# A change to a kernel

A Trainium2 kernel in Tile. Each change is traced through the code before it is run; then its result is given, and at the end why.

## The inputs

From the reference program:

~~~python
D_MODEL = 1024
BATCH = 1
SEQ = 2048
DEPTH = 1
MIX_WIDTH = D_MODEL
ATTN_HEAD_DIM = 64
ATTN_WIDTH = MIX_WIDTH // 2
ATTN_HEADS = ATTN_WIDTH // ATTN_HEAD_DIM
ATTN_KV_HEADS = ATTN_HEADS // 4
ATTN_KV_WIDTH = ATTN_KV_HEADS * ATTN_HEAD_DIM
WINDOW = 128
ATTN_BLOCK = 128
HGRN_KEY_DIM = 128
HGRN_WIDTH = MIX_WIDTH - ATTN_WIDTH
HGRN_HEADS = HGRN_WIDTH // HGRN_KEY_DIM
HGRN_VAL_DIM = HGRN_WIDTH // HGRN_HEADS
HGRN_KEY_WIDTH = HGRN_HEADS * HGRN_KEY_DIM
CHUNK = 64
IN_SPLITS = (ATTN_WIDTH, ATTN_KV_WIDTH, ATTN_KV_WIDTH, HGRN_KEY_WIDTH, HGRN_KEY_WIDTH, HGRN_WIDTH, HGRN_WIDTH)
IN_COLS = sum(IN_SPLITS)
IN_OFFSETS = tuple(int(s) for s in np.cumsum(IN_SPLITS)[:-1])
D_FF = ((8 * D_MODEL) // 3 + 255) // 256 * 256
CONV_WIDTH = 3
N_MOD = 6
EPS = 1e-6
kernel_name = "hymba_style_swa_sink_hgrn2_convffn_adaln"
_drawn_inputs = setup_inputs
def setup_inputs(seed: int = 0) -> dict:
    key = jax.random.key(seed)
    ks = jax.random.split(key, 18)
    f32 = jnp.float32
    def normal(k, shape, scale):
        return jax.random.normal(k, shape, f32) * scale
    def gain(k, shape):
        return 1.0 + 0.05 * jax.random.normal(k, shape, f32)
    return {
        "x": normal(ks[0], (BATCH, SEQ, D_MODEL), 1.0),
        "c": normal(ks[1], (BATCH, D_MODEL), 1.0),
        "ada_w": normal(ks[2], (DEPTH, D_MODEL, N_MOD * D_MODEL), 0.5 * D_MODEL ** -0.5),
        "ada_b": normal(ks[3], (DEPTH, N_MOD * D_MODEL), 0.02),
        "mix_norm_g": gain(ks[4], (DEPTH, D_MODEL)),
        "w_in": normal(ks[5], (DEPTH, D_MODEL, IN_COLS), D_MODEL ** -0.5),
        "b_in": normal(ks[6], (DEPTH, IN_COLS), 0.02),
        "attn_sinks": normal(ks[7], (DEPTH, ATTN_HEADS), 0.5),
        "attn_out_g": gain(ks[8], (DEPTH, ATTN_WIDTH)),
        "hgrn_lb_logits": normal(ks[9], (DEPTH + 1, HGRN_KEY_WIDTH), 0.5),
        "hgrn_out_g": gain(ks[10], (DEPTH, HGRN_WIDTH)),
        "w_out": normal(ks[11], (DEPTH, MIX_WIDTH, D_MODEL), MIX_WIDTH ** -0.5),
        "ffn_norm_g": gain(ks[12], (DEPTH, D_MODEL)),
        "w_up": normal(ks[13], (DEPTH, D_MODEL, 2 * D_FF), D_MODEL ** -0.5),
        "conv_w": normal(ks[14], (DEPTH, CONV_WIDTH, D_FF), CONV_WIDTH ** -0.5),
        "conv_b": normal(ks[15], (DEPTH, D_FF), 0.02),
        "w_down": normal(ks[16], (DEPTH, D_FF, D_MODEL), D_FF ** -0.5),
        "final_norm_g": gain(ks[17], (D_MODEL,)),
    }
def setup_inputs(seed=0):
    import zlib
    import numpy as np
    out = dict(_drawn_inputs(seed))
    spreads = {}
    factors = {'mix_norm_g': 4.266,
     'b_in': 4.078,
     'attn_sinks': 200.0,
     'attn_out_g': 25.741,
     'hgrn_lb_logits': 8.0,
     'hgrn_out_g': 7.74,
     'ffn_norm_g': 4.108,
     'conv_b': 26.143}
    for name, (base, spread) in spreads.items():
        noise = np.random.default_rng([zlib.crc32(name.encode()), seed]).standard_normal(out[name].shape)
        drawn = base * np.exp(spread * noise) if base else spread * noise
        out[name] = __import__('jax').numpy.asarray(drawn.astype(out[name].dtype))
    for name, factor in factors.items():
        out[name] = (out[name] * factor).astype(out[name].dtype)
    return out
~~~

## The kernel

This version passes the check below. Parts that the changes do not touch are left out, as marked.

~~~python
from contextlib import ExitStack
import concourse.bass as bass
import concourse.tile as tile
from concourse import mybir
from concourse.masks import make_identity
from concourse._compat import with_exitstack
F32 = mybir.dt.float32
F32R = mybir.dt.float32r
I32 = mybir.dt.int32
U32 = mybir.dt.uint32
AF = mybir.ActivationFunctionType
ALU = mybir.AluOpType
# ... lines 13 to 15 left out
P = 128
D = 1024
KT = D // P
KH = KT // 2
# ... lines 20 to 22 left out
GT = 512
NG = T // GT
BPG = GT // P
# ... lines 26 to 30 left out
class InOrder:
    def __init__(self, tc, engine):
        self.tc, self.engine, self.pinned = tc, engine, False
    def __getattr__(self, name):
        fn = getattr(self.engine, name)
# ... lines 36 to 42 left out
def kernel_body(ctx, tc, x, c, ada_w, ada_b, mix_norm_g, w_in, b_in, attn_sinks, attn_out_g,
# ... lines 44 to 46 left out
    V, S, G, TE, SY = (InOrder(tc, e) for e in (nc.vector, nc.scalar, nc.gpsimd, nc.tensor, nc.sync))
    def pin(on, *engines):
        for e in engines:
            e.pinned = on
    x_v, out_v = x[0], out[0]
    ada_v = ada_w[0].rearrange("(k p) n -> p k n", p=P)
# ... lines 53 to 56 left out
    const = ctx.enter_context(tc.tile_pool(name="const", bufs=1))
# ... lines 58 to 68 left out
    def bank(name, tag):
        return psp.tile([P, 512], F32, tag=tag, bufs=BANKS[tag], name=name)
# ... lines 71 to 75 left out
    wp = early.enter_context(tc.tile_pool(name="wp", bufs=3))
    def w_tiles(shape, nm):
        return (wp.tile(shape, F32R, tag="whi", name=f"{nm}h"), wp.tile(shape, F32R, tag="wlo", name=f"{nm}l"))
    def w_raw(shape, nm):
        return wp.tile(shape, F32, tag="wraw", bufs=4, name=f"{nm}r")
    ident = const.tile([P, P], F32, name="ident")
# ... lines 82 to 91 left out
        for nm, src, n, view in specs:
# ... lines 93 to 101 left out
    def col(nm, i=0, n=1):
        o = names[nm] + i
        return cols[:, o:o + n]
    modc = const.tile([P, 48], F32, name="modc")
    abm = const.tile([P, 4, KT], F32, name="abm")
    def mod_sums(eng, raw, ns, times=True):
# ... lines 108 to 111 left out
    def mod_col(ps, raw, n, by=None):
# ... lines 113 to 117 left out
        V.scalar_tensor_tensor(out=abm[:, slot, ks_], in0=modc[:, scale0 + k0:scale0 + k0 + n], scalar=1.0,
                               in1=col(gname, k0, n), op0=ALU.add, op1=ALU.mult)
        V.tensor_copy(out=abm[:, slot + 1, ks_], in_=modc[:, shift0 + k0:shift0 + k0 + n])
    def rstd_of(pool, ss, n, width, nm):
        v = pool.tile([P, n], F32, tag="rs_v", bufs=4, name=f"rv_{nm}")
        G.tensor_scalar(out=v, in0=ss, scalar1=1.0 / width, scalar2=EPS, op0=ALU.mult, op1=ALU.add)
        r = pool.tile([P, n], F32, tag="rs_r", bufs=4, name=f"rr_{nm}")
        G.tensor_tensor(out=r, in0=v, in1=mhalf[:, 0:n], op=ALU.pow)
        return r
    def split(src, hi, lo, hi_eng=None, lo_eng=None):
        if hi_eng is V:
            V.tensor_copy(out=hi, in_=src)
        else:
            S.activation(hi, src, AF.Copy)
        (lo_eng or V).tensor_tensor(out=lo, in0=src, in1=hi.bitcast(F32), op=ALU.subtract)
# ... lines 133 to 137 left out
        V.tensor_tensor(out=ss[:, 0:1], in0=ss[:, 0:1], in1=ss[:, 1:2], op=ALU.add)
        return rstd_of(pool, ss[:, 0:1], 1, D, nm)
    def modulate_k(pool, xn, slot, k, hhi, hlo, nm, tag, bufs, ps, hi_eng=None):
        for b in range(BPG):
            TE.transpose(ps[:, b * P:(b + 1) * P], xn[b][k // 4][:, k % 4 * P:(k % 4 + 1) * P], ident)
        hf = pool.tile([P, GT], F32, tag=tag, bufs=bufs, name=f"hf_{nm}_{k}")
        S.activation(hf, ps, AF.Identity, scale=abm[:, slot, k:k + 1], bias=abm[:, slot + 1, k:k + 1])
        split(hf, hhi[:, k, :], hlo[:, k, :], hi_eng)
    def mm3(ps, lh, ll, rh, rl, first, last):
        TE.matmul(ps, lhsT=lh, rhs=rh, start=first, stop=False)
        TE.matmul(ps, lhsT=lh, rhs=rl, start=False, stop=False)
        TE.matmul(ps, lhsT=ll, rhs=rh, start=False, stop=last)
    def t_block(pool, i, nm):
        return (pool.tile([P, KH, GT], F32R, tag=f"T{i}h", name=f"{nm}h"),
                pool.tile([P, KH, GT], F32R, tag=f"T{i}l", name=f"{nm}l"))
    def load_wout(pool, nh, kh):
        w = t_block(pool, 3 + 2 * nh + kh, f"wo{nh}{kh}")
        for q in range(2):
            k0 = kh * KH + 2 * q
            r = w_raw([P, 2, 512], f"wor{nh}{kh}{q}")
# ... lines 158 to 169 stand in the diff
            TE.matmul(ps[:, i:i + 1], lhsT=to[:, i, :], rhs=ones[:, 0:1], start=True, stop=True)
        V.tensor_tensor(out=modc[:, t:t + 4], in0=ps[:, 0:4], in1=col("ada_b", t, 4), op=ALU.add)
    def store_gate(i, row):
        gp = bank(f"gate_t{i}", "tp")
        t = 16 + 24 * i
        TE.transpose(gp[0:8, 0:P], modc[:, t:t + 8], ident)
        V.tensor_copy(out=row, in_=gp[0:8, 0:P])
        SY.dma_start(out=mod_d[8 * i:8 * i + 8, :], in_=row)
    with ExitStack() as mx:
        hp_ = mx.enter_context(tc.tile_pool(name="hp", bufs=1))
        m1 = mx.enter_context(tc.tile_pool(name="m1", bufs=1))
        setup = ExitStack()
        su = setup.enter_context(tc.tile_pool(name="su", bufs=1))
        pin(True, V, S, G, TE, SY)
        rA = su.tile([P, P], F32, name="rA")
        rc = su.tile([KT, P], F32, name="rc")
        SY.dma_start(out=rc, in_=rows_of(c[0]))
# ... lines 187 to 193 left out
        cond = const.tile([P, KT], F32, name="cond")
        S.activation(cond, psC[:, 0:KT], AF.Sigmoid)
        V.tensor_tensor(out=cond, in0=psC[:, 0:KT], in1=cond, op=ALU.mult)
# ... lines 197 to 205 left out
                    xi[0] = mt.tile([P, 2, D], F32, tag="i_tok", bufs=1, name=f"x_{b}")
# ... lines 207 to 223 left out
        V.tensor_copy(out=cols[:, 0:nA], in_=psA[:, 0:nA])
        abg = su.tile([P, KT], F32, name="abg")
        V.scalar_tensor_tensor(out=abg, in0=col("ada_b", KT, KT), scalar=1.0, in1=col("mix_g", 0, KT), op0=ALU.add,
                               op1=ALU.mult)
# ... lines 228 to 234 left out
            return (hp_.tile([P, KT, GT], F32R, tag="hhi", name=f"hhi_{nm}"),
                    hp_.tile([P, KT, GT], F32R, tag="hlo", name=f"hlo_{nm}"))
        def low(nm):
            return G if nm.split("_", 1)[1] in ['v_0', 'k_0', 'hq_0', 'hg_2'] else V
        def load_w(c0, nm):
# ... lines 240 to 244 left out
        def load_wi(pp, nm):
            c0 = 1792 + pp * 256
            ws = []
# ... lines 248 to 254 left out
        def load_wq(pp, nm):
            ws = [w_tiles([P, KT, P], f"{nm}_{jj}") for jj in range(2)]
            for q in range(2):
                kq = slice(4 * q, 4 * q + 4)
                r = w_raw([P, 4, 2, P], f"{nm}_{q}")
                for kvg in range(2):
                    c0 = kvg * 256 + pp * P
                    SY.dma_start(out=r[:, :, kvg, :], in_=win_v[:, kq, c0:c0 + P])
                for jj in range(2):
                    wh, wl = (t[:, kq, :].rearrange("p k (g e) -> p k g e", g=2) for t in ws[jj])
                    split(r[:, :, :, jj * 64:(jj + 1) * 64], wh, wl, lo_eng=low(nm))
            return ws
        units = []
        for g in range(NG):
            def add(key, fn, a):
                units.append(((g,) + key, fn, a, f"w{g}_" + "_".join(str(e) for e in key)))
            if g > 0:
                for h in range(2):
# ... lines 273 to 287 stand in the diff
        loaded = []
        def weights(*key, ahead=2):
            n = index[key]
            while len(loaded) < min(n + 1 + ahead, len(units)):
                _, fn, a, nm = units[len(loaded)]
                loaded.append(fn(a, nm))
            w = loaded[n]
            return w
        first_cols = [768, 896, 1280, 1408, 1024]
        w0r, w0 = [], []
        for i in range(len(first_cols)):
            w0r.append(w_raw([P, KT, P], f"w0_{i}") if i < 4 else su.tile([P, KT, P], F32, name=f"w0_{i}r"))
            w0.append((su.tile([P, KT, P], F32R, name=f"w0h_{i}"), su.tile([P, KT, P], F32R, name=f"w0l_{i}")))
        def load_w0(kh):
            kq = slice(kh * KH, (kh + 1) * KH)
# ... lines 303 to 309 left out
        ps0 = [bank(f"ps0_{i}", t) for i, t in zip(range(len(first_cols)), ("mm", "mm", "mm", "hg", "hg", "at"))]
# ... lines 311 to 335 left out
        def first_h(k):
            hf = su.tile([P, GT], F32, tag="ln", bufs=3, name=f"hf_h0_{k}")
# ... lines 338 to 416 left out
        SY.dma_start(out=sink, in_=attn_sinks[0].partition_broadcast(P))
        nsink = m1.tile([P, 8], F32, name="nsink")
        V.tensor_scalar(out=nsink, in0=sink, scalar1=-1.0, scalar2=None, op0=ALU.mult)
        bi_bc = m1.tile([P, 512], F32, name="bi_bc")
        SY.dma_start(out=bi_bc, in_=b_in[0, 1792:2304].partition_broadcast(P))
        ip = su.tile([P, P], I32, name="ip")
        G.iota(ip, pattern=[[0, P]], base=0, channel_multiplier=1)
        it = su.tile([P, P], I32, name="it")
        G.iota(it, pattern=[[1, P]], base=0, channel_multiplier=0)
        ix = su.tile([P, P], I32, name="ix")
        V.tensor_tensor(out=ix, in0=ip, in1=it, op=ALU.bitwise_xor)
        fx = su.tile([P, P], F32, name="fx")
        V.tensor_copy(out=fx, in_=ix)
        fp = su.tile([P, P], F32, name="fp")
        V.tensor_copy(out=fp, in_=ip)
        ft = su.tile([P, P], F32, name="ft")
        V.tensor_copy(out=ft, in_=it)
        mc_q = m1.tile([P, P], U32, name="mc_q")
        V.tensor_tensor(out=mc_q, in0=ft, in1=fp, op=ALU.is_le)
        mc_s = m1.tile([P, P], F32, name="mc_s")
        V.tensor_tensor(out=mc_s, in0=fp, in1=ft, op=ALU.is_le)
        mp_s = m1.tile([P, P], F32, name="mp_s")
        V.tensor_tensor(out=mp_s, in0=fp, in1=ft, op=ALU.is_gt)
        up_s = su.tile([P, P], F32, name="up_s")
        V.tensor_tensor(out=up_s, in0=ft, in1=fp, op=ALU.is_gt)
# ... lines 442 to 445 left out
        V.tensor_single_scalar(out=ix, in_=ip, scalar=1, op=ALU.bitwise_and)
        V.tensor_copy(out=odd, in_=ix)
        V.tensor_scalar(out=even, in0=odd, scalar1=-1.0, scalar2=1.0, op0=ALU.mult, op1=ALU.add)
# ... lines 449 to 463 left out
        V.tensor_copy(out=diag, in_=ident)
        ones_r = m1.tile([P, P], F32R, name="ones_r")
        V.tensor_copy(out=ones_r, in_=ones[:, 0:1].broadcast_to([P, P]))
        def bc4(m):
            return m.unsqueeze(1).broadcast_to([P, 4, P])
        setup.close()
        mt2 = mx.enter_context(tc.tile_pool(name="mt2", bufs=2, reuse_waits="tile"))
        qa = mx.enter_context(tc.tile_pool(name="qa", bufs=1, reuse_waits="tile"))
        kd = [qa.tile([P, P + GT], F32R, name=f"kd{e}") for e in range(2)]
        kl = [qa.tile([P, P + GT], F32R, name=f"kl{e}") for e in range(2)]
        for t in kd:
            V.tensor_copy(out=t[:, 0:P], in_=ones[:, 0:1].broadcast_to([P, P]))
        for e in range(2):
            hp, op = slice(e * 64, e * 64 + 64), slice(64 - e * 64, 128 - e * 64)
            V.tensor_scalar(out=kl[e][op, :], in0=mc_s[op, 0:1].broadcast_to([64, P + GT]), scalar1=0.0, scalar2=None,
                            op0=ALU.mult)
            V.tensor_copy(out=kl[e][hp, 0:P], in_=ones[hp, 0:1].broadcast_to([64, P]))
        hgp = ExitStack()
# ... lines 482 to 528 stand in the diff
                    for e in range(2):
                        hp = slice(e * 64, e * 64 + 64)
                        V.tensor_copy(out=kl[e][hp, 0:P], in_=kl[e][hp, GT:GT + P])
                for e in range(2):
                    hp = slice(e * 64, e * 64 + 64)
                    for rows in (hp, slice(64 - e * 64, 128 - e * 64)):
                        S.activation(kd[e][rows, P:], ps[hp, :], AF.Identity, bias=col("b_in", 4)[hp, :])
                for e in range(2):
# ... lines 537 to 567 stand in the diff
                    b, kvg = divmod(u, 2)
                    gb = g * BPG + b
                    bs = slice(b * P, (b + 1) * P)
                    hp = slice(kvg * 64, kvg * 64 + 64)
                    nm = f"{gb}_{kvg}"
                    comb = mt2.tile([P, 4, P], F32, tag="comb", bufs=3, name=f"comb_{nm}")
                    if gb == 0:
                        V.memset(comb, NEG)
                    for jp in range(2):
                        ps = bank(f"sc_{nm}_{jp}", "hg").rearrange("p (j n) -> p j n", j=2)
                        for j in range(2):
                            q = qT[2 * jp + j][kvg]
                            ws = slice(b * P, (b + 2) * P)
                            TE.matmul(ps[:, j, :], lhsT=q[:, bs], rhs=kd[kvg][:, ws], start=True, stop=False)
                            TE.matmul(ps[:, j, :], lhsT=q[:, bs], rhs=kl[kvg][:, ws], start=False, stop=True)
# ... lines 583 to 599 left out
                def values(u):
                    b, kvg = divmod(u, 2)
                    gb = g * BPG + b
                    hp = slice(kvg * 64, kvg * 64 + 64)
# ... lines 604 to 609 left out
                    pc = mt2.tile([P, 4, P], F32, tag="pc", name=f"pc_{nm}")
                    V.tensor_tensor(out=pc, in0=pst, in1=bc4(mc_s), op=ALU.mult)
                    if gb > 0:
                        pp_ = mt2.tile([P, 4, P], F32, tag="pp", name=f"pp_{nm}")
# ... lines 614 to 621 left out
                        osbs[b] = mt2.tile([P, 8, 64], F32, tag="osb", name=f"osb_{gb}")
                    V.tensor_tensor(out=osbs[b][:, hs, :], in0=ops,
                                    in1=st_[u][:, 4, :].unsqueeze(2).broadcast_to([P, 4, 64]), op=ALU.mult)
                def finish(b):
                    gb = g * BPG + b
                    osf = osbs[b].rearrange("p h e -> p (h e)")
                    mo = mt2.tile([P, 4, P], F32, tag="mo", name=f"mo_{gb}")
                    ss = mt2.tile([P, 1], F32, tag="ss", bufs=4, name=f"ssa_{gb}")
                    S.activation(mo.rearrange("p a b -> p (a b)"), osf, AF.Square, accum_out=ss)
                    r = rstd_of(mt2, ss, 1, 512, f"a{gb}")
                    V.tensor_scalar(out=osf, in0=osf, scalar1=r, scalar2=None, op0=ALU.mult)
                    pst = bank(f"att_t{gb}", "at")
                    for k in range(4):
                        TE.transpose(pst[:, k * P:(k + 1) * P], osf[:, k * P:(k + 1) * P], ident)
                    V.tensor_tensor(out=mo, in0=pst.rearrange("p (a b) -> p a b", a=4),
                                    in1=col("ag", 0, 4).unsqueeze(2).broadcast_to([P, 4, P]), op=ALU.mult)
                    SY.dma_start(out=mix_d[g][:, b, 0:4, :], in_=mo)
                n = 2 * BPG
                scores(0)
                scores(1)
                for u in range(n):
# ... lines 643 to 648 stand in the diff
                v_prev[0] = v_tok[:, BPG - 1, :]
            qs, ks, fs, ats, on, kts, tots = {}, {}, {}, {}, {}, {}, {}
            def gate_mul(pool, ps, bcol, tag, bufs, nm):
                a = pool.tile([P, GT], F32, tag=tag, bufs=bufs, name=f"a_{nm}")
                S.activation(a, ps, AF.Identity, bias=bcol)
                sg = mt2.tile([P, GT], F32, tag="sg", bufs=2, name=f"s_{nm}")
                S.activation(sg, ps, AF.Sigmoid, bias=bcol)
                G.tensor_tensor(out=a, in0=a, in1=sg, op=ALU.mult)
                return a
            def hg_q(h, ps):
                qs[h] = gate_mul(mt, ps, col("b_in", 6 + h), "q", 4, f"q{g}_{h}")
            def hg_f(h, ps):
                f = mt.tile([P, GT], F32, tag="f", name=f"f_{g}_{h}")
                S.activation(f, ps, AF.Sigmoid, bias=col("b_in", 10 + h))
                V.tensor_scalar(out=f, in0=f, scalar1=omc[:, h:h + 1], scalar2=lbc[:, h:h + 1], op0=ALU.mult,
                                op1=ALU.add)
# ... lines 665 to 674 stand in the diff
                        cs = slice(cc * P, (cc + 1) * P)
                        TE.matmul(ps[:, cs], lhsT=ks[h][:, cs], rhs=qs[h][:, cs], start=True, stop=True)
                    return ps.rearrange("p (a b) -> p a b", a=4)
                def sums(h, hi, lo, label):
                    n = hi.shape[1]
                    ps = bank(f"lv_{g}_{h}_{label}", "hg")[:, 0:n]
# ... lines 681 to 726 stand in the diff
                        q, k, at = qs[h], ks[h], ats[h]
                        nm = f"{g}_{h}"
                        if w <= 16:
                            ps = full(h, w)
                        else:
                            ps = bank(f"lv_{nm}_{w}", "hg").rearrange("p (a b) -> p a b", a=4)
                            for cc in range(4):
                                for s0 in range(0, P, 2 * w):
                                    a0 = cc * P + s0
                                    TE.matmul(ps[s0:s0 + w, cc, s0 + w:s0 + 2 * w], lhsT=k[:, a0:a0 + w],
                                              rhs=q[:, a0 + w:a0 + 2 * w], start=True, stop=True)
                        scaled(h, w)
                        if w <= 16:
                            V.copy_predicated(at, bc4(lev[w]), ps)
                        else:
# ... lines 742 to 759 stand in the diff
                        cs = slice(cc * P, (cc + 1) * P)
# ... lines 761 to 766 stand in the diff
                    nm = f"{g}_{h}"
                    hc = slice(h * P, (h + 1) * P)
                    ups = bank(f"U_{nm}", "hg").rearrange("p (a b) -> p a b", a=4)
                    for cc in range(4):
                        TE.matmul(ups[:, cc, :], lhsT=kts[h][:, cc, :], rhs=i_tok[:, cc, hc], start=True, stop=True)
                    mid = mt.tile([P, 3, P], F32, tag="mid", name=f"mid_{nm}")
                    car = m1.tile([P, P], F32, tag=f"car{h}", bufs=2, name=f"car_{nm}")
                    st_in[h] = [scar.get(h)] + [mid[:, i, :] for i in range(3)]
                    for cc in range(4):
                        dst = car if cc == 3 else mid[:, cc, :]
                        if st_in[h][cc] is None:
                            V.tensor_copy(out=dst, in_=ups[:, cc, :])
                        else:
# ... lines 780 to 785 stand in the diff
                    ops = bank(f"ho_{nm}", "hg").rearrange("p (a b) -> p a b", a=4)
                    for cc in range(4):
                        cs = slice(cc * P, (cc + 1) * P)
                        s_in = st_in[h][cc]
                        TE.matmul(ops[:, cc, :], lhsT=ats[h][:, cc, :], rhs=i_tok[:, cc, hc], start=True,
                                  stop=s_in is None)
                        if s_in is not None:
                            TE.matmul(ops[:, cc, :], lhsT=qs[h][:, cs], rhs=s_in, start=False, stop=True)
                    on[h] = mt2.tile([P, 4, P], F32, tag="on", bufs=4, name=f"on_{nm}")
                    S.activation(on[h], ops, AF.Square)
                    ss = mt.tile([P, 4], F32, tag="ss4", bufs=4, name=f"ssh_{nm}")
# ... lines 797 to 802 stand in the diff
                pst = bank(f"otp_{nm}", "tp")
                for cc in range(4):
                    TE.transpose(pst[:, cc * P:(cc + 1) * P], on[h][:, cc, :], ident)
                V.scalar_tensor_tensor(out=gt, in0=pst, scalar=col("hg", h), in1=gt, op0=ALU.mult, op1=ALU.mult)
# ... lines 807 to 852 stand in the diff
                proj_h(hg_out, h, "hg")
                if g + 1 == NG and h == 1:
                    wo = [[load_wout(tb, 0, kh) for kh in range(2)]]
            if g + 1 < NG:
# ... lines 857 to 865 stand in the diff
        return ta if i < 3 else tb if i < 5 else tb2
    sp = late.enter_context(tc.tile_pool(name="sp", bufs=1, reuse_waits="tile"))
    gp_ = late.enter_context(tc.tile_pool(name="gp", bufs=1, reuse_waits="tile"))
    wk = late.enter_context(tc.tile_pool(name="wk", bufs=1, reuse_waits="tile"))
    mod_f = mod_d.rearrange("r e -> (r e)")
    ring = ("mm", "hg", "at", "mm", "hg", "at", "mm")
    def acc(name):
        turn[0] += 1
        return bank(name, ring[turn[0] % len(ring)])
    def w4(name, dt=F32, n=D):
        return wk.tile([P, n], dt, tag="w4", bufs=6, name=name)
    def w2(name):
        return wk.tile([P, GT], F32, tag="w2", bufs=2, name=name)
# ... lines 879 to 884 left out
        SY.dma_start(out=t, in_=mod_f[i * D:(i + 1) * D].partition_broadcast(P))
# ... lines 886 to 888 left out
        SY.dma_start(out=r, in_=mix_d[b // BPG][:, b % BPG, :, :])
# ... lines 890 to 892 left out
        SY.dma_start(out=xt, in_=x_v[b * P:(b + 1) * P, :])
# ... lines 894 to 897 left out
        V.tensor_scalar(out=xn, in0=xt, scalar1=r, scalar2=None, op0=ALU.mult)
        return b, xn
    def turn_block(b, xn):
        hf = w4(f"hf{b}")
# ... lines 902 to 911 left out
        SY.dma_start(out=h2_d[b // 8][:, :, t0:t0 + P], in_=hf.rearrange("p (k t) -> p k t", k=KT))
# ... lines 913 to 920 left out
        SY.dma_start(out=rl, in_=h2_d[hf_][:, k, :].rearrange("p (c t) -> p c t", c=2))
        rh = w_raw([P, 2, GT], f"th{hf_}_{k}")
        SY.dma_start(out=rh, in_=h2_d[hf_][:, KH + k, :].rearrange("p (c t) -> p c t", c=2))
# ... lines 924 to 943 left out
    def prep_up_raw(hf_, ff):
        nm = f"{hf_}_{ff}"
        raw = []
# ... lines 947 to 955 left out
        G.tensor_tensor(out=st[:, 0, :], in0=rv[:, 0, :], in1=rv[:, 1, :], op=ALU.add)
        G.tensor_tensor(out=rv[:, 0, :], in0=ru[:, 0, :], in1=rv[:, 0, :], op=ALU.subtract)
        G.tensor_tensor(out=st[:, 1, :], in0=st[:, 0, :], in1=ru[:, 0, :], op=ALU.subtract)
# ... lines 959 to 961 left out
    def prep_up_sums(nm, ru, st, wu, wv):
        ws = (sp.tile([P, KT, P], F32R, tag="sh", name=f"ws{nm}h"), sp.tile([P, KT, P], F32R, tag="sl", name=f"ws{nm}l"))
        split(st, flat(ws[0]).rearrange("p (a n) -> p a n", a=2), flat(ws[1]).rearrange("p (a n) -> p a n", a=2))
        G.tensor_tensor(out=st[:, 1, :], in0=ru[:, 1, :], in1=st[:, 1, :], op=ALU.subtract)
        w4_ = (sp.tile([P, KH, P], F32R, tag="s4h", name=f"w4{nm}h"), sp.tile([P, KH, P], F32R, tag="s4l", name=f"w4{nm}l"))
        split(st[:, 1, :], flat(w4_[0]), flat(w4_[1]))
        def part(w, i):
# ... lines 969 to 974 left out
        nm = f"{hf_}_{ff}"
# ... lines 976 to 979 left out
        V.tensor_copy(out=ub[:, 0:2], in_=halo[:, ff, :])
        def add(dst, ps, other):
            V.tensor_tensor(out=dst, in0=ps, in1=other, op=ALU.add)
# ... lines 983 to 1006 left out
        V.scalar_tensor_tensor(out=cc, in0=ub[:, 1:1 + HT], scalar=col("cw", NFF + ff), in1=cc, op0=ALU.mult,
                               op1=ALU.add)
        V.scalar_tensor_tensor(out=cc, in0=ub[:, 0:HT], scalar=col("cw", ff), in1=cc, op0=ALU.mult, op1=ALU.add)
        S.activation(cc, cc, AF.Silu)
        V.tensor_tensor(out=cc, in0=cc, in1=vv.rearrange("p c t -> p (c t)"), op=ALU.mult)
# ... lines 1012 to 1020 left out
        G.tensor_tensor(out=sm[:, :, 0, :], in0=a[:, :, 1, :], in1=b[:, :, 1, :], op=ALU.add)
        G.tensor_tensor(out=a[:, :, 1, :], in0=a[:, :, 0, :], in1=a[:, :, 1, :], op=ALU.subtract)
        G.tensor_tensor(out=sm[:, :, 1, :], in0=sm[:, :, 0, :], in1=a[:, :, 0, :], op=ALU.subtract)
        G.tensor_tensor(out=sm[:, :, 2, :], in0=b[:, :, 0, :], in1=sm[:, :, 1, :], op=ALU.subtract)
# ... lines 1025 to 1028 left out
        SY.dma_start(out=rl, in_=h2_d[1][:, k, :].rearrange("p (c t) -> p c t", c=2))
        rh = w_raw([P, 2, GT], f"ch{k}")
        SY.dma_start(out=rh, in_=h2_d[1][:, KH + k, :].rearrange("p (c t) -> p c t", c=2))
        G.tensor_tensor(out=rl[:, 0, :], in0=rl[:, 1, :], in1=rl[:, 0, :], op=ALU.subtract)
        G.tensor_tensor(out=rl[:, 1, :], in0=rh[:, 1, :], in1=rl[:, 1, :], op=ALU.subtract)
# ... lines 1034 to 1066 left out
    def out_mm(b, nh):
        (ah, al), xt = mixes[b]
        ps = acc(f"ps_o{b}_{nh}")
        for k in range(KT):
            wh, wl = (t[:, k % KH, :] for t in wo[nh][k // KH])
            mm3(ps, ah[:, k, :], al[:, k, :], wh, wl, k == 0, k == KT - 1)
        ns = slice(nh * 512, (nh + 1) * 512)
# ... lines 1074 to 1081 left out
    def sum_gate_w(i):
# ... lines 1083 to 1085 left out
        to = gate_sum[0][:, 2 * (i % 2):2 * (i % 2) + 2, :].rearrange("p a n -> p (a n)")
# ... lines 1087 to 1149 left out
    def place(key):
        return ctx.enter_context(tc.tile_pool(name=f"d_{key}", bufs=1, reuse_waits="tile"))
# ... lines 1152 to 1156 left out
    def half_rows(name):
        return places["part"].tile([P, D], F32, tag="sp", bufs=2, name=name)
# ... lines 1159 to 1205 left out
    def ahead(at, depth):
# ... lines 1207 to 1237 left out
        def add(dst, p, other):
            V.tensor_tensor(out=dst, in0=ps[p], in1=other, op=ALU.add)
# ... lines 1240 to 1318 left out
def kernel(**inputs):
# ... lines 1320 to 1326 left out
    for name in _INS:
        a = _np.ascontiguousarray(inputs[name])
        arrays[f"in_{name}_dram"] = a
        args.append(nc.dram_tensor(f"in_{name}_dram", a.shape, _mybir.dt.from_np(a.dtype), kind="ExternalInput").ap())
    for i, (shape, dtype) in enumerate(_OUTS):
        dt = _mybir.dt.from_np(_np.dtype(dtype))
        args.append(nc.dram_tensor(f"out_{i}_dram", shape, dt, kind="ExternalOutput").ap())
# ... lines 1334 to 1338 left out
~~~

## The check

Each version is built for the chip and then run in the instruction-level simulator with its race detector on. The run must end, and the outputs must be finite and agree with the reference within bounds. A version can fail by a data race, a semaphore race, a deadlock, NaN or inf, wrong values, a read of memory that it has not written, or a refusal by the build. The simulator fills memory that was never written with NaN and refuses most reads of bytes that still belong to an earlier tile. Tile gives a tile its slot at its first write; tiles of one tag take their slots in the order in which the code first writes them, while other ready work may be reordered; a deadlock over slots is found when the kernel is built.

## Change 1, to the kernel above

~~~diff
--- before.py
+++ after.py
@@ -158,12 +158,6 @@
             SY.dma_start(out=r, in_=wout_v[:, k0:k0 + 2, nh * 512:(nh + 1) * 512])
             split(r, w[0][:, 2 * q:2 * q + 2, :], w[1][:, 2 * q:2 * q + 2, :], lo_eng=G if q else V)
         return w
-    def mod_part(t, raw, to):
-        SY.dma_start(out=raw, in_=ada_v[:, :, t * P:(t + 1) * P])
-        V.tensor_tensor(out=raw, in0=raw, in1=cond.unsqueeze(2).broadcast_to([P, KT, P]), op=ALU.mult)
-        for n in (4, 2):
-            V.tensor_tensor(out=raw[:, 0:n, :], in0=raw[:, 0:n, :], in1=raw[:, n:2 * n, :], op=ALU.add)
-        V.tensor_tensor(out=to[:, t % 4, :], in0=raw[:, 0, :], in1=raw[:, 1, :], op=ALU.add)
     def mod_cols_of(t, to):
         ps = bank(f"mod_ps{t}", "tp")
         for i in range(4):
@@ -273,15 +267,15 @@
                     add(("hq", h), load_w, 768 + h * P)
                     add(("hf", h), load_w, 1280 + h * P)
             add(("i", 0), load_wi, 0)
+            add(("k", 0), load_w, 512)
             add(("i", 1), load_wi, 1)
             for h in range(2, 4):
                 if g > 0 or h >= 3:
                     add(("hq", h), load_w, 768 + h * P)
                 add(("hf", h), load_w, 1280 + h * P)
-            add(("k", 0), load_w, 512)
             add(("qp", 0), load_wq, 0)
+            add(("v", 0), load_w, 640)
             add(("qp", 1), load_wq, 1)
-            add(("v", 0), load_w, 640)
             for h in range(4):
                 add(("hg", h), load_w, 2304 + h * P)
         index = {u[0]: n for n, u in enumerate(units)}
@@ -482,47 +476,68 @@
         mt = hgp.enter_context(tc.tile_pool(name="mt", bufs=2, side="right", reuse_waits="tile"))
         scar = {}
         v_prev = [None]
-        defer = list(range(16, 40))
-        part = []
-        def mod_cols():
-            if part:
-                mod_cols_of(*part.pop())
+        MSTEPS = [(n, k) for n in range(6) for k in range(KT)]
+        mraw, mpart, mdone = [], [], [0]
+        def load_mod():
+            i = mdone[0] + len(mraw)
+            if i < len(MSTEPS):
+                n, k = MSTEPS[i]
+                raw = mt2.tile([P, 4 * P], F32, tag="ada", bufs=2, name=f"ada_{n}_{k}")
+                SY.dma_start(out=raw, in_=ada_v[:, k, 16 * P + n * 4 * P:16 * P + (n + 1) * 4 * P])
+                mraw.append(raw)
+        def mod_step():
+            if mdone[0] == len(MSTEPS):
+                return
+            n, k = MSTEPS[mdone[0]]
+            raw = mraw.pop(0)
+            mdone[0] += 1
+            load_mod()
+            if k == 0:
+                mpart[:] = [mt2.tile([P, 4, P], F32, tag="part", bufs=1, name=f"part_{n}")]
+            acc_ = mpart[0].rearrange("p a n -> p (a n)")
+            if k == 0:
+                V.tensor_scalar(out=acc_, in0=raw, scalar1=cond[:, 0:1], scalar2=None, op0=ALU.mult)
+            else:
+                V.scalar_tensor_tensor(out=acc_, in0=raw, scalar=cond[:, k:k + 1], in1=acc_, op0=ALU.mult, op1=ALU.add)
+            if k == KT - 1:
+                mod_cols_of(16 + 4 * n, mpart[0])
+        load_mod()
         def mod_end():
             for k in range(KT):
                 mod_ab(2, "ffn_g", 24, 32, k, 1)
             store_gate(0, m1.tile([8, P], F32, name="grow0"))
         for g in range(NG):
             hhi, hlo = hh
-            def after():
-                if defer:
-                    t = defer.pop(0)
-                    if t % 4 == 0:
-                        mod_cols()
-                        part.append((t, mt2.tile([P, 4, P], F32, tag="part", bufs=1, name=f"part_{t}")))
-                    mod_part(t, mt2.tile([P, KT, P], F32, tag="ada", bufs=1, name=f"ada_{t}"), part[-1][1])
             def proj(w, name):
                 ps = bank(name, "mm")
                 for k in range(KT):
                     mm3(ps, w[0][:, k, :], w[1][:, k, :], hhi[:, k, :], hlo[:, k, :], k == 0, k == KT - 1)
                 return ps
-            def proj_i():
-                i_tok = mt.tile([P, BPG, 512], F32, tag="i_tok", bufs=1, name=f"itok_{g}")
-                for pp in range(2):
-                    ws = weights(g, "i", pp)
-                    for bp in range(2):
-                        ps = bank(f"ps_i{g}_{pp}_{bp}", "mm").rearrange("p (a b) -> p a b", a=2)
-                        for bb in range(2):
-                            b = 2 * bp + bb
-                            bs = slice(b * P, (b + 1) * P)
-                            for k in range(KT):
-                                wh, wl = (t[:, k % 4, :] for t in ws[k // 4])
-                                mm3(ps[:, bb, :], hhi[:, k, bs], hlo[:, k, bs], wh, wl, k == 0, k == KT - 1)
-                        cs = slice(pp * 256, (pp + 1) * 256)
-                        V.tensor_tensor(out=i_tok[:, 2 * bp:2 * bp + 2, cs], in0=ps,
-                                        in1=bi_bc[:, cs].unsqueeze(1).broadcast_to([P, 2, 256]), op=ALU.add)
-                return i_tok
-            def proj_attn():
-                ps = proj(weights(g, "k", 0), f"ps_k{g}")
+            def steps(w, name, fn):
+                w, ps = w(), bank(name, "mm")
+                for k in range(KT):
+                    mm3(ps, w[0][:, k, :], w[1][:, k, :], hhi[:, k, :], hlo[:, k, :], k == 0, k == KT - 1)
+                    if k % 2 and k < KT - 1:
+                        yield
+                fn(ps)
+                yield
+            def steps_i(pp):
+                ws = weights(g, "i", pp)
+                for bp in range(2):
+                    ps = bank(f"ps_i{g}_{pp}_{bp}", "mm").rearrange("p (a b) -> p a b", a=2)
+                    for bb in range(2):
+                        b = 2 * bp + bb
+                        bs = slice(b * P, (b + 1) * P)
+                        for k in range(KT):
+                            wh, wl = (t[:, k % 4, :] for t in ws[k // 4])
+                            mm3(ps[:, bb, :], hhi[:, k, bs], hlo[:, k, bs], wh, wl, k == 0, k == KT - 1)
+                            if k == 3 or k == KT - 1 and bb == 0:
+                                yield
+                    cs = slice(pp * 256, (pp + 1) * 256)
+                    V.tensor_tensor(out=i_tok[:, 2 * bp:2 * bp + 2, cs], in0=ps,
+                                    in1=bi_bc[:, cs].unsqueeze(1).broadcast_to([P, 2, 256]), op=ALU.add)
+                    yield
+            def take_k(ps):
                 if g > 0:
                     for t in kd:
                         V.tensor_copy(out=t[:, 0:P], in_=t[:, GT:GT + P])
@@ -537,31 +552,44 @@
                     hp = slice(e * 64, e * 64 + 64)
                     V.scalar_tensor_tensor(out=kl[e][hp, P:], in0=ps[hp, :], scalar=col("b_in", 4)[hp, :],
                                            in1=kd[e][hp, P:].bitcast(F32), op0=ALU.add, op1=ALU.subtract)
-                qT = []
-                for pp in range(2):
-                    ws = weights(g, "qp", pp)
-                    for jj in range(2):
-                        j = 2 * pp + jj
-                        ps = proj(ws[jj], f"ps_q{g}_{j}")
-                        pair = [qa.tile([P, GT], F32R, tag=f"q{j}{e}", name=f"q_{g}_{j}{e}") for e in range(2)]
-                        for e in range(2):
-                            hp = slice(e * 64, e * 64 + 64)
-                            S.activation(pair[e][hp, :], ps[hp, :], AF.Identity, bias=col("qb", j)[hp, :])
-                        for e in range(2):
-                            hp = slice(e * 64, e * 64 + 64)
-                            op = slice(64 - e * 64, 128 - e * 64)
-                            V.scalar_tensor_tensor(out=pair[e][op, :], in0=ps[hp, :], scalar=col("qb", j)[hp, :],
-                                                   in1=pair[e][hp, :].bitcast(F32), op0=ALU.add, op1=ALU.subtract)
-                        qT.append(pair)
-                ps = proj(weights(g, "v", 0), f"ps_v{g}")
+            qT, vts = [], []
+            def take_q(ps):
+                j = len(qT)
+                pair = [qa.tile([P, GT], F32R, tag=f"q{j}{e}", name=f"q_{g}_{j}{e}") for e in range(2)]
+                for e in range(2):
+                    hp = slice(e * 64, e * 64 + 64)
+                    S.activation(pair[e][hp, :], ps[hp, :], AF.Identity, bias=col("qb", j)[hp, :])
+                for e in range(2):
+                    hp = slice(e * 64, e * 64 + 64)
+                    op = slice(64 - e * 64, 128 - e * 64)
+                    V.scalar_tensor_tensor(out=pair[e][op, :], in0=ps[hp, :], scalar=col("qb", j)[hp, :],
+                                           in1=pair[e][hp, :].bitcast(F32), op0=ALU.add, op1=ALU.subtract)
+                qT.append(pair)
+            def take_v(ps):
                 vT = mt2.tile([P, GT], F32, tag="mo", name=f"vT_{g}")
                 S.activation(vT, ps, AF.Identity, bias=col("b_in", 5))
+                vts.append(vT)
+            def turn_v():
                 ps = bank(f"vtp_{g}", "tp")
                 for b in range(BPG):
-                    TE.transpose(ps[:, b * P:(b + 1) * P], vT[:, b * P:(b + 1) * P], ident)
+                    TE.transpose(ps[:, b * P:(b + 1) * P], vts[0][:, b * P:(b + 1) * P], ident)
                 v_tok = mt2.tile([P, BPG, P], F32, tag="v_tok", name=f"vtok_{g}")
                 V.tensor_copy(out=v_tok, in_=ps.rearrange("p (a b) -> p a b", a=BPG))
-                return qT, v_tok
+                return v_tok
+            def steps_q(j):
+                return steps(lambda: weights(g, "qp", j // 2)[j % 2], f"ps_q{g}_{j}", take_q)
+            def steps_h(fn, h, nm):
+                return steps(lambda: weights(g, nm, h), f"ps_{nm}{g}_{h}", lambda ps: fn(h, ps))
+            def run(*gens):
+                for gen in gens:
+                    for _ in gen:
+                        pass
+            def weave(gen, *fill):
+                rest = (i for one in fill for i in one)
+                for _ in gen:
+                    next(rest, None)
+                for _ in rest:
+                    pass
             def attention(qT, v_tok):
                 st_, cm, osbs = {}, {}, {}
                 def scores(u):
@@ -643,6 +671,7 @@
                     if u + 2 < n:
                         scores(u + 2)
                     values(u)
+                    mod_step()
                     if u % 2 == 0 and u > 0:
                         finish(u // 2 - 1)
                 finish(BPG - 1)
@@ -665,10 +694,47 @@
                 k = mt.tile([P, GT], F32, tag="K", bufs=2, name=f"K_{g}_{h}")
                 V.tensor_scalar(out=k, in0=f, scalar1=-1.0, scalar2=1.0, op0=ALU.mult, op1=ALU.add)
                 fs[h], ks[h] = f, k
+            ph, pl, p1 = {}, {}, {}
+            def scaled(h, w):
+                q4 = qs[h].rearrange("p (n a h) -> p n a h", a=2, h=w)
+                k4 = ks[h].rearrange("p (n a h) -> p n a h", a=2, h=w)
+                t3 = tots[h].rearrange("p (n a) -> p n a", a=2)
+                ns = GT // (2 * w)
+                V.tensor_tensor(out=q4[:, :, 1, :], in0=q4[:, :, 1, :],
+                                in1=t3[:, :, 0:1].broadcast_to([P, ns, w]), op=ALU.mult)
+                V.tensor_tensor(out=k4[:, :, 0, :], in0=k4[:, :, 0, :],
+                                in1=t3[:, :, 1:2].broadcast_to([P, ns, w]), op=ALU.mult)
+                nt = mt.tile([P, ns], F32, tag=f"tot{w}", name=f"tot_{g}_{h}_{w}")
+                V.tensor_tensor(out=nt, in0=t3[:, :, 0], in1=t3[:, :, 1], op=ALU.mult)
+                tots[h] = nt
+            def hg_prep(h):
+                ats[h] = mt.tile([P, 4, P], F32, tag="AT", name=f"AT_{g}_{h}")
+                tots[h] = fs[h]
+                G.memset(ats[h], 0.0)
+                ph[h] = [mt2.tile([P, GT], F32R, tag=t, bufs=b, name=f"ph{i}_{g}_{h}")
+                         for i, (t, b) in enumerate((("comb", 3), ("pp", 2)))]
+                pl[h] = [mt2.tile([P, GT], F32R, tag=t, bufs=2, name=f"pl{i}_{g}_{h}")
+                         for i, t in enumerate(("pc", "osb"))]
+                p1[h] = mt2.tile([P, 2, GT // 2], F32R, tag="mo", name=f"p1_{g}_{h}")
+                raw = mt.tile([P, GT], F32, tag="ln", bufs=3, name=f"raw0_{g}_{h}")
+                V.tensor_tensor(out=raw, in0=qs[h], in1=ks[h], op=ALU.mult)
+                split(raw, ph[h][0], pl[h][0], lo_eng=G)
+                V.tensor_tensor(out=qs[h], in0=qs[h], in1=fs[h], op=ALU.mult)
+                q2, k2 = (t.rearrange("p (n a) -> p n a", a=2) for t in (qs[h], ks[h]))
+                raw = mt.tile([P, GT], F32, tag="ln", bufs=3, name=f"raw1_{g}_{h}")[:, 0:GT // 2]
+                V.tensor_tensor(out=raw, in0=q2[:, :, 1], in1=k2[:, :, 0], op=ALU.mult)
+                split(raw, p1[h][:, 0, :], p1[h][:, 1, :], lo_eng=G)
+                scaled(h, 1)
+                q4 = qs[h].rearrange("p (n a h) -> p n a h", a=2, h=2)[:, :, 1, :]
+                k4 = ks[h].rearrange("p (n a h) -> p n a h", a=2, h=2)[:, :, 0, :]
+                raw = mt.tile([P, GT], F32, tag="ln", bufs=3, name=f"raw2_{g}_{h}")
+                full4 = [P, GT // 4, 2, 2]
+                V.tensor_tensor(out=raw.rearrange("p (n t s) -> p n t s", t=2, s=2),
+                                in0=q4.unsqueeze(3).broadcast_to(full4), in1=k4.unsqueeze(2).broadcast_to(full4),
+                                op=ALU.mult)
+                split(raw, ph[h][1], pl[h][1], lo_eng=G)
+                scaled(h, 2)
             def hg_scores(hs_):
-                for h in hs_:
-                    ats[h] = mt.tile([P, 4, P], F32, tag="AT", name=f"AT_{g}_{h}")
-                    tots[h] = fs[h]
                 def full(h, label):
                     ps = bank(f"lv_{g}_{h}_{label}", "hg")
                     for cc in range(4):
@@ -681,46 +747,6 @@
                     TE.matmul(ps, lhsT=ones_r, rhs=hi, start=True, stop=False)
                     TE.matmul(ps, lhsT=ones_r, rhs=lo, start=False, stop=True)
                     return ps
-                ph, pl, p1 = {}, {}, {}
-                for h in hs_:
-                    G.memset(ats[h], 0.0)
-                    ph[h] = [mt2.tile([P, GT], F32R, tag=t, bufs=b, name=f"ph{i}_{g}_{h}")
-                             for i, (t, b) in enumerate((("comb", 3), ("pp", 2)))]
-                    pl[h] = [mt2.tile([P, GT], F32R, tag=t, bufs=2, name=f"pl{i}_{g}_{h}")
-                             for i, t in enumerate(("pc", "osb"))]
-                    p1[h] = mt2.tile([P, 2, GT // 2], F32R, tag="mo", name=f"p1_{g}_{h}")
-                    raw = mt.tile([P, GT], F32, tag="ln", bufs=3, name=f"raw0_{g}_{h}")
-                    V.tensor_tensor(out=raw, in0=qs[h], in1=ks[h], op=ALU.mult)
-                    split(raw, ph[h][0], pl[h][0], lo_eng=G)
-                    V.tensor_tensor(out=qs[h], in0=qs[h], in1=fs[h], op=ALU.mult)
-                    q2, k2 = (t.rearrange("p (n a) -> p n a", a=2) for t in (qs[h], ks[h]))
-                    raw = mt.tile([P, GT], F32, tag="ln", bufs=3, name=f"raw1_{g}_{h}")[:, 0:GT // 2]
-                    V.tensor_tensor(out=raw, in0=q2[:, :, 1], in1=k2[:, :, 0], op=ALU.mult)
-                    split(raw, p1[h][:, 0, :], p1[h][:, 1, :], lo_eng=G)
-                def scaled(h, w):
-                    q4 = qs[h].rearrange("p (n a h) -> p n a h", a=2, h=w)
-                    k4 = ks[h].rearrange("p (n a h) -> p n a h", a=2, h=w)
-                    t3 = tots[h].rearrange("p (n a) -> p n a", a=2)
-                    ns = GT // (2 * w)
-                    V.tensor_tensor(out=q4[:, :, 1, :], in0=q4[:, :, 1, :],
-                                    in1=t3[:, :, 0:1].broadcast_to([P, ns, w]), op=ALU.mult)
-                    V.tensor_tensor(out=k4[:, :, 0, :], in0=k4[:, :, 0, :],
-                                    in1=t3[:, :, 1:2].broadcast_to([P, ns, w]), op=ALU.mult)
-                    nt = mt.tile([P, ns], F32, tag=f"tot{w}", name=f"tot_{g}_{h}_{w}")
-                    V.tensor_tensor(out=nt, in0=t3[:, :, 0], in1=t3[:, :, 1], op=ALU.mult)
-                    tots[h] = nt
-                for h in hs_:
-                    scaled(h, 1)
-                    q4 = qs[h].rearrange("p (n a h) -> p n a h", a=2, h=2)[:, :, 1, :]
-                    k4 = ks[h].rearrange("p (n a h) -> p n a h", a=2, h=2)[:, :, 0, :]
-                    raw = mt.tile([P, GT], F32, tag="ln", bufs=3, name=f"raw2_{g}_{h}")
-                    full4 = [P, GT // 4, 2, 2]
-                    V.tensor_tensor(out=raw.rearrange("p (n t s) -> p n t s", t=2, s=2),
-                                    in0=q4.unsqueeze(3).broadcast_to(full4), in1=k4.unsqueeze(2).broadcast_to(full4),
-                                    op=ALU.mult)
-                    split(raw, ph[h][1], pl[h][1], lo_eng=G)
-                for h in hs_:
-                    scaled(h, 2)
                 w = 4
                 while w <= 64:
                     for h in hs_:
@@ -742,18 +768,22 @@
                             for s0 in range(0, P, 2 * w):
                                 S.activation(at[s0:s0 + w, :, s0 + w:s0 + 2 * w],
                                              ps[s0:s0 + w, :, s0 + w:s0 + 2 * w], AF.Copy)
+                        yield
                     w *= 2
                 for h in hs_:
                     ps = sums(h, ph[h][0], pl[h][0], "d")
                     V.copy_predicated(ats[h], bc4(diag), ps.rearrange("p (a b) -> p a b", a=4))
+                    yield
                     ps = sums(h, p1[h][:, 0, :], p1[h][:, 1, :], "1")
                     V.copy_predicated(ats[h].rearrange("p c (n a) -> p c n a", a=2)[:, :, :, 1],
                                       lev[1, 0].rearrange("p n h -> p (n h)").unsqueeze(1).broadcast_to([P, 4, P // 2]),
                                       ps.rearrange("p (c n) -> p c n", c=4))
+                    yield
                     ps = sums(h, ph[h][1], pl[h][1], "2").rearrange("p (c n t s) -> p c n t s", c=4, t=2, s=2)
                     at2 = ats[h].rearrange("p c (n a h) -> p c n a h", a=2, h=2)[:, :, :, 1, :]
                     for e in range(2):
                         V.copy_predicated(at2, lev[2, e].unsqueeze(1).broadcast_to([P, 4, P // 4, 2]), ps[:, :, :, :, e])
+                    yield
                 for h in hs_:
                     pst = bank(f"ktp_{g}_{h}", "hg")
                     for cc in range(4):
@@ -761,6 +791,7 @@
                         TE.transpose(pst[:, cs], ks[h][:, cs], ident)
                     kts[h] = mt.tile([P, 4, P], F32, tag="KT", name=f"KT_{g}_{h}")
                     S.activation(kts[h], pst.rearrange("p (a b) -> p a b", a=4), AF.Copy)
+                    yield
             def hg_state(hs_):
                 st_in = {}
                 for h in hs_:
@@ -780,6 +811,7 @@
                             V.scalar_tensor_tensor(out=dst, in0=st_in[h][cc], scalar=tots[h][:, cc:cc + 1],
                                                    in1=ups[:, cc, :], op0=ALU.mult, op1=ALU.add)
                     scar[h] = car
+                    yield
                 for h in hs_:
                     nm = f"{g}_{h}"
                     hc = slice(h * P, (h + 1) * P)
@@ -797,6 +829,7 @@
                     V.tensor_reduce(out=ss, in_=on[h], axis=AX.X, op=ALU.add)
                     r = rstd_of(mt, ss, 4, P, f"h{nm}")
                     V.tensor_tensor(out=on[h], in0=ops, in1=r.unsqueeze(2).broadcast_to([P, 4, P]), op=ALU.mult)
+                    yield
             def hg_out(h, ps):
                 nm = f"{g}_{h}"
                 gt = gate_mul(mt2, ps, col("b_in", 18 + h), "gt", 2, f"g{nm}")
@@ -807,46 +840,42 @@
                 SY.dma_start(out=mix_d[g][:, :, 4 + h, :], in_=gt.rearrange("p (b t) -> p b t", b=BPG))
             def proj_h(fn, h, nm):
                 fn(h, proj(weights(g, nm, h), f"ps_{nm}{g}_{h}"))
+            i_tok = mt.tile([P, BPG, 512], F32, tag="i_tok", bufs=1, name=f"itok_{g}")
+            pin(True, S, TE)
             if g == 0:
                 hg_q(0, ps0[0])
+                hg_f(0, ps0[2])
+                hg_prep(0)
                 hg_q(1, ps0[1])
-                hg_f(0, ps0[2])
                 hg_f(1, ps0[3])
-                for h in range(2, 3):
-                    hg_q(h, ps0[2 + h])
+                hg_q(2, ps0[4])
             else:
-                for h in range(2):
-                    proj_h(hg_q, h, "hq")
-                    proj_h(hg_f, h, "hf")
-            weights(g, "i", 0, ahead=1)
-            pin(True, S)
-            hg_scores((0, 1))
-            i_tok = proj_i()
-            hg_state((0, 1))
-            pin(False, S)
-            pin(True, S)
-            for h in range(2, 4):
-                if g > 0 or h >= 3:
-                    proj_h(hg_q, h, "hq")
-                after()
-                proj_h(hg_f, h, "hf")
-                after()
-            pin(False, S)
-            weights(g, "k", 0)
-            pin(True, S)
-            hg_scores((2, 3))
-            hg_state((2, 3))
-            pin(False, S)
+                run(steps_h(hg_q, 0, "hq"), steps_h(hg_f, 0, "hf"), steps_h(hg_q, 1, "hq"))
+                hg_prep(0)
+                run(steps_h(hg_f, 1, "hf"))
+            hg_prep(1)
+            run(steps_i(0), steps(lambda: weights(g, "k", 0), f"ps_k{g}", take_k))
+            q2 = [] if g == 0 else [steps_h(hg_q, 2, "hq")]
+            weave(hg_scores((0, 1)), steps_i(1), *q2, steps_h(hg_f, 2, "hf"))
+            hg_prep(2)
+            mod_step()
+            weave(hg_state((0, 1)), steps_h(hg_q, 3, "hq"), steps_h(hg_f, 3, "hf"))
+            mod_step()
+            hg_prep(3)
+            run(steps_q(0), steps(lambda: weights(g, "v", 0), f"ps_v{g}", take_v), steps_q(1))
+            v_tok = turn_v()
+            mod_step()
+            weave(hg_scores((2, 3)), steps_q(2), steps_q(3))
+            mod_step()
+            run(hg_state((2, 3)))
+            pin(False, S, TE)
             if g + 1 < NG:
                 xs = [load_x((g + 1) * BPG + b) for b in range(BPG)]
             if g + 1 == NG:
                 hgp.close()
                 tb = late.enter_context(tc.tile_pool(name="tb", bufs=1, side="right", reuse_waits="tile"))
-            after()
-            qkv = proj_attn()
-            after()
             weights(g, "hg", 0)
-            attention(*qkv)
+            attention(qT, v_tok)
             for h in range(4):
                 if g + 1 < NG:
                     norm_x(xs[h], (g + 1) * BPG + h)
@@ -857,9 +886,8 @@
                 hh = new_h(f"{g + 1}")
                 for k in range(KT):
                     modulate_k(mt, xs, 0, k, hh[0], hh[1], f"h{g + 1}", "ln", 3, spare(f"tp{g + 1}_{k}"), V)
-        mod_cols()
         mod_end()
-        assert not defer
+        assert mdone[0] == len(MSTEPS)
     tb2 = late.enter_context(tc.tile_pool(name="tb2", bufs=1, reuse_waits="tile"))
     ta = late.enter_context(tc.tile_pool(name="ta", bufs=1, reuse_waits="tile"))
     def t_pool(i):
~~~

### Trace

1. The hunks in order.
 - `mod_part` is removed.
 - The weight unit order changes: `k` moves after `i 0`, and `v` moves between `qp 0` and `qp 1`.
 - The modulation work becomes `load_mod`/`mod_step`, with tags `ada` (bufs=2) and `part` (bufs=1) in `mt2`.
 - The projections become generators `steps` and `steps_i`, on "mm" banks.
 - `proj_attn` is broken into `take_k`, `take_q`, `take_v` and `turn_v`.
 - `mod_step()` is added in the attention loop.
 - `hg_prep(h)` takes over the front of `hg_scores`: tags `AT`, `ln`, `tot1`, `tot2` in `mt`, and `comb`, `pp`, `pc`, `osb`, `mo` in `mt2`.
 - `hg_scores` and `hg_state` yield.
 - The body of the g loop is reordered under `pin(True, S, TE)`.
 - The end asserts `mdone[0]`.

2. Modulation count. `MSTEPS` has 6*8 = 48 entries. SEQ 2048 over GT 512 gives 4 groups. Each trip calls `mod_step` 4 times in the body and 8 times in `attention` (n = 2*4), so 12 per trip and 48 in all. The assertion holds. First trip: n=0, k=0 reads columns 2048:2560 of row block 0, that is t=16..19. At k=7 `mod_cols_of(16, ...)` runs. The last entry is n=5, ending in `mod_cols_of(36, ...)`, which covers t=36..39. The old range 16..39 is covered.

3. Modulation data. `acc_` at k=0 is a multiply that overwrites all 512 columns, so no unwritten byte is read. For k=1..7 it adds `raw*cond[:, k]`. The sum over k on each partition is the same sum as the old tree, in another order. `mraw` holds one tile when `pop(0)` is reached, because `load_mod()` ran before the loop and again after each pop. The index i = mdone + 0 after the increment is the next entry. Bytes: old `ada` 8*128*4 = 4096 in one slot, new 2048 in two slots, so no growth.

4. Weight order. For g>0 the calls are hq0, hf0, hq1, hf1, i0, k, i1, hq2, hf2, hq3, hf3, qp0, v, qp0 again, qp1, qp1 again, and then the `hg` units. This is the unit order, and for g=0 too without the first entries. The second use of qp0 (`steps_q(1)`) takes `loaded[n]`, whose tiles keep their slots until their last matmul. Right data, wherever the slots allow it.

5. Is a `K` tile overwritten too soon? `K` has bufs=2. `hg_f(2)` is woven into `hg_scores((0, 1))`, which yields 10 + 6 + 2 = 18 times. In g=0 the fill has 8 + 4 = 12 steps, so K_2 is created after the twelfth yield, while `ktp_{g}_0` reads `ks[0]` in step 17. K_2's first write is on V and must wait for that transpose. V is not in `pin(True, S, TE)`, and the transposes of step 17 do not need K_2. The slot wait is met and K_0 is intact.

6. `AT` also has bufs=2. `hg_prep(2)` memsets AT_2 on G while AT_0 is still read in `hg_state((0, 1))`. G is not pinned here and `split` in `hg_prep(2)` does not read AT_2, so the S and TE chains do not hang on it. This closes by the same rule as step 5.

7. The `mt2` tags in `hg_prep`, one trip, g=0. `comb` has 3 slots and `pp`, `pc`, `osb` 2 each. Preps 0 and 1 take two of each, and preps 2 and 3 reuse them after the sums of `hg_scores((0, 1))`, which were written earlier. `mo` gives no bufs, so it has the pool's 2 (`mt2` is opened with bufs=2). Its sequence is p1_0, p1_1, then p1_2, p1_3, which take over the two slots once `sums(h, p1[h][:, 0, :], ...)` for h=0,1 has run.

8. What comes next under `mo`? The body continues
 `hg_prep(3)`
 `run(steps_q(0), steps(lambda: weights(g, "v", 0), f"ps_v{g}", take_v), steps_q(1))`
 `v_tok = turn_v()`
 `weave(hg_scores((2, 3)), steps_q(2), steps_q(3))`.
 `take_v` creates `vT = mt2.tile([P, GT], F32, tag="mo", ...)` and S writes it. That is a third `mo` tile while p1_2 and p1_3 are live. Their last reads are the TE matmuls of `sums(h, p1[h][:, 0, :], p1[h][:, 1, :], "1")` inside `hg_scores((2, 3))`, the last line above. Before the change `hg_scores((2, 3))` stood complete before `proj_attn()`, so the slots were free by then.

9. Can TE run those sums ahead of vT? `turn_v` issues four `TE.transpose(..., vts[0][:, ...], ident)`, which read vT, before `hg_scores((2, 3))` issues anything on TE. `pin(True, S, TE)` covers the whole stretch and ends only after `run(hg_state((2, 3)))`. The body of `InOrder.__getattr__` is partly left out; its class name and `pinned` flag say that a pinned engine keeps program order. So the sums for h=2 stand behind the vT transposes on TE.

10. The cycle by hand. The S activation into vT waits for a `mo` slot. The slot waits for the sums matmuls that read p1_2 or p1_3. Those matmuls wait behind the `vtp_0` transposes in TE's order. The transposes wait for the S activation into vT. S has its own copy of the knot: the level copies for w=32 and 64 (`S.activation(at[...])`) stand behind the vT activation. No buffer count other than 2 is given for `mo`, and no read of p1_2 comes earlier: `split` writes p1 in `hg_prep`, and only `sums` reads it.

11. Could p1_3 be first written after vT? The `split` of `hg_prep(3)` comes before it in the code, and tiles of one tag are first written in code order. Its S activation is also earlier in pinned order. Both slots are therefore taken when vT asks.

12. The remaining places. `i_tok` is created before any `steps_i` body runs, and `take_k` reads `kd` columns GT:GT+P before rewriting them. The PSUM group in `steps` stays on its own "mm" bank while other banks are filled between yields. The Trainium skill's PSUM page ties the clearing of accumulate bits to the bank written, so weaving groups on different banks leaves the sums whole.

13. Weighing. Steps 2 to 6 and 12 show no wrong data. The three-tile demand on the two `mo` slots in steps 8 to 11 arises in the first trip of the g loop and on every schedule that keeps S and TE in order. Slot waits of this kind are found at build. The forecast is a deadlock over `mo`.

Verdict before the run: it deadlocks (chance of passing: 5 in 100).

### Result

The version deadlocked.

~~~text
DeadlockException: Deadlock detected!
Tile x_4_1850 (needed by I-1851, InstDMACopy from kernel.py::37) is waiting for a slot of tag 'i_tok' of pool 'mt' (bufs=1); all of that tag's slots are held by itok_0_718.
Tile ada_1_2_2230 (needed by I-2231, InstDMACopy from kernel.py::37) is waiting for a slot of tag 'ada' of pool 'mt2' (bufs=2); all of that tag's slots are held by ada_1_0_2111, ada_1_1_2166.
Tile part_1_2168 (needed by I-2169, InstTensorScalarPtr from kernel.py::37) is waiting for a slot of tag 'part' of pool 'mt2' (bufs=1); all of that tag's slots are held by part_0_1277.
Tile AT_1_0_2711 (needed by I-2712, InstMemset from kernel.py::37) is waiting for a slot of tag 'AT' of pool 'mt' (bufs=2); all of that tag's slots are held by AT_0_2_1247, AT_0_3_1422.
Tile x_7_0_1857 (needed by I-1859, InstDMACopy from kernel.py::37) is waiting for a slot of tag 'q' of pool 'mt' (bufs=4); all of that tag's slots are held by a_q0_2_767, a_q0_3_1378, x_6_0_1853, x_6_1_1854.
Tile comb_0_1_1892 (needed by I-1893, InstMemset from kernel.py::37) is waiting for a slot of tag 'comb' of pool 'mt2' (bufs=3); all of that tag's slots are held by comb_0_0_1867, ph0_0_2_1249, ph0_0_3_1424.
Tile vT_0_1530 (needed by I-1531, InstActivation from kernel.py::37) is waiting for a slot of tag 'mo' of pool 'mt2' (bufs=2); all of that tag's slots are held by p1_0_2_1253, p1_0_3_1428.
Tile w1_hf_0r_2479 (needed by I-2480, InstDMACopy from kernel.py::37) is waiting for a slot of tag 'wraw' of pool 'wp' (bufs=4); all of that tag's slots are held by w0_hg_1r_1583, w0_hg_2r_1861, w0_hg_3r_2369, w1_hq_0r_2424.
If the tiles on a line above must be live at the same time, raise bufs= for their tag or give some of them another tag.
  line 1362, in kernel: with _tile.TileContext(nc) as tc:
~~~

## Trying a fix

Step 10 found this fault: the message has vT_0_1530 (I-1531, an activation) waiting for tag 'mo', bufs=2, held by p1_0_2_1253 and p1_0_3_1428. vT needs a slot outside that cycle; the equally large 'gt' slots idle until hg_out and add no space.

~~~diff
--- before.py
+++ after.py
@@ -567,5 +567,5 @@
                 qT.append(pair)
             def take_v(ps):
-                vT = mt2.tile([P, GT], F32, tag="mo", name=f"vT_{g}")
+                vT = mt2.tile([P, GT], F32, tag="gt", bufs=2, name=f"vT_{g}")
                 S.activation(vT, ps, AF.Identity, bias=col("b_in", 5))
                 vts.append(vT)
~~~

The first vT finds a free 'gt' slot; later ones wait only for the previous trip's hg_out stores. Its last readers, the turn_v transposes, precede this trip's hg_out, so both directions close. Shape, dtype and bufs match gate_mul's tiles, adding no bytes. The main risk is a hidden fault: pinned weight splits wait for the three 'whi' slots while hg_scores is woven in, although the matmuls that free them appear early enough. Chance of passing: 77 in 100.

The patched version passed the check.

The run confirms that giving `vT` another tag breaks the cycle, and that no second fault was hidden behind it in the simulator; the patched version was not run on a chip. This cures the fault and keeps every line of the change's new order. What it gives up is a little independence: from the second trip on, vT's first write can wait for `gt` stores of the previous trip's `hg_out`. That nothing else uses `gt` before `hg_out` rests partly on left-out lines; the passing run shows only that no such use blocked `vT`. Running `take_v` and `turn_v` after `hg_scores((2, 3))` would also put the readers of the `mo` tiles first.

## Why change 1 failed

When all of a tag's slots are held, a new tile may take one only after the last use by one of the holders, so on pinned engines at least one holder's last use must not stand behind anything that waits for the new tile. The rule comes from the slot rule of the check, the two `mo` buffers and the pinned order. Before the change, `proj_attn()` created vT after `hg_scores((2, 3))` and `hg_state((2, 3))` were complete in the code, so the readers of the `mo` tiles were always ahead of it. The other waiting tiles in the message are likely work queued behind this knot.

On a chip. The build stops while the instructions are being ordered, so no program exists and nothing reaches a chip.

The trace in hindsight. Steps 8 to 10 decided it: the third `mo` tile, the vT transposes ahead of the sums on TE, and the closed cycle.

Step 10 is false in "only `sums` reads it" and in "no read of p1_2 comes earlier": `split` also reads the high half, in `in1=hi.bitcast(F32)` on G, before `sums`. The last readers remain the sums, so the cycle stands.

Two smaller slips change nothing. Step 4 says that g=0 lacks only the first entries, but `hq 2` is missing there too, both from the units and from the calls (`q2 = []`). Step 7 lets preps 2 and 3 reuse the slots of every tag, but `comb` has three, so prep 2 takes the third one and only prep 3 reuses one.

Recounted and right: 48 steps as 12 per trip, 18 yields, 12 fill steps, 4096 bytes against two slots of 2048.

Step 9 rested on the left-out body of `InOrder`; the deadlock fits its reading. Step 4 left the weight slots open; the patched version keeps the changed unit order and passed, so they did not block it.

To carry over. When a projection or its evacuation is moved ahead of work on pinned engines, list every tile sharing its pool tag that is still live there. If they fill the tag's slots, check that at least one of them can be released without the new tile: neither its last readers nor anything they wait for may stand, on a pinned engine, behind the new tile's first write or behind work that waits for it.
